# A change to a kernel

A Trainium2 kernel in Tile for eight cores. Each change is traced through the code before it is run; then its result is given, and at the end why.

## The inputs

From the reference program:

~~~python
D_MODEL = 1024
BATCH = 1
SEQ = 512
DEPTH = 1
HEAD_DIM = 64
DSA_HEADS = 8
DSA_Q_RANK = 256
DSA_KV_RANK = 128
IDX_HEADS = 4
IDX_DIM = 64
DSA_TOPK_MAX = 256
MOBA_HEADS = 8
MOBA_BLOCK = 256
MOBA_TOPK = 3
D_FF = 2816
N_MOD = 9
DSA_Q_CHUNK = 128
MOBA_Q_CHUNK = 16
EPS = 1e-6
DSA_WIDTH = DSA_HEADS * HEAD_DIM
MOBA_WIDTH = MOBA_HEADS * HEAD_DIM
IN_SPLITS = (DSA_Q_RANK, DSA_KV_RANK, IDX_DIM, IDX_HEADS, MOBA_WIDTH, MOBA_WIDTH, MOBA_WIDTH, D_MODEL, D_MODEL)
IN_WIDTH = DSA_Q_RANK + DSA_KV_RANK + IDX_DIM + IDX_HEADS + 3 * MOBA_WIDTH + 2 * D_MODEL
kernel_name = "hybrid_dsa_moba_macaron_adaln"
_drawn_inputs = setup_float32
def setup_float32(seed: int = 0) -> dict:
    key = jax.random.key(0)
    ks = jax.random.split(key, 32)
    def nrm(k, shape, scale):
        return jax.random.normal(k, shape, jnp.float32) * scale
    def gain(k, shape):
        return 1.0 + 0.02 * jax.random.normal(k, shape, jnp.float32)
    L = DEPTH
    return {
        "x": nrm(ks[0], (BATCH, SEQ, D_MODEL), 1.0),
        "c": nrm(ks[1], (BATCH, D_MODEL), 1.0),
        "w_ada": nrm(ks[2], (L, D_MODEL, N_MOD * D_MODEL), 0.1 * D_MODEL ** -0.5),
        "b_ada": nrm(ks[3], (L, N_MOD * D_MODEL), 0.01),
        "g_ffn1": gain(ks[4], (L, D_MODEL)),
        "w1_ffn1": nrm(ks[5], (L, D_MODEL, D_FF), D_MODEL ** -0.5),
        "w3_ffn1": nrm(ks[6], (L, D_MODEL, D_FF), D_MODEL ** -0.5),
        "w2_ffn1": nrm(ks[7], (L, D_FF, D_MODEL), D_FF ** -0.5),
        "g_mix": gain(ks[8], (L, D_MODEL)),
        "w_in": nrm(ks[9], (L, D_MODEL, IN_WIDTH), D_MODEL ** -0.5),
        "g_cq": gain(ks[10], (L, DSA_Q_RANK)),
        "g_ckv": gain(ks[11], (L, DSA_KV_RANK)),
        "g_kidx": gain(ks[12], (L, IDX_DIM)),
        "b_kidx": nrm(ks[13], (L, IDX_DIM), 0.01),
        "w_uq": nrm(ks[14], (L, DSA_Q_RANK, DSA_HEADS, HEAD_DIM), DSA_Q_RANK ** -0.5),
        "w_qidx": nrm(ks[15], (L, DSA_Q_RANK, IDX_HEADS, IDX_DIM), DSA_Q_RANK ** -0.5),
        "w_uk": nrm(ks[16], (L, DSA_KV_RANK, DSA_HEADS, HEAD_DIM), DSA_KV_RANK ** -0.5),
        "w_uv": nrm(ks[17], (L, DSA_KV_RANK, DSA_HEADS, HEAD_DIM), DSA_KV_RANK ** -0.5),
        "w_proj_dsa": nrm(ks[18], (L, DSA_WIDTH, D_MODEL), DSA_WIDTH ** -0.5),
        "w_proj_moba": nrm(ks[19], (L, MOBA_WIDTH, D_MODEL), MOBA_WIDTH ** -0.5),
        "w_out": nrm(ks[20], (L, D_MODEL, D_MODEL), D_MODEL ** -0.5),
        "g_ffn2": gain(ks[21], (L, D_MODEL)),
        "w1_ffn2": nrm(ks[22], (L, D_MODEL, D_FF), D_MODEL ** -0.5),
        "w3_ffn2": nrm(ks[23], (L, D_MODEL, D_FF), D_MODEL ** -0.5),
        "w2_ffn2": nrm(ks[24], (L, D_FF, D_MODEL), D_FF ** -0.5),
        "g_final": gain(ks[25], (D_MODEL,)),
    }
def setup_float32(seed=0):
    import zlib
    import numpy as np
    out = dict(_drawn_inputs(seed))
    spreads = {}
    factors = {'g_ffn1': 2.668, 'g_ckv': 8.0, 'b_kidx': 2.989, 'g_ffn2': 7.078, 'g_final': 2.799}
    for name, (base, spread) in spreads.items():
        noise = np.random.default_rng([zlib.crc32(name.encode()), seed]).standard_normal(out[name].shape)
        drawn = base * np.exp(spread * noise) if base else spread * noise
        out[name] = __import__('jax').numpy.asarray(drawn.astype(out[name].dtype))
    for name, factor in factors.items():
        out[name] = (out[name] * factor).astype(out[name].dtype)
    return out
def setup_inputs():
    return {k: jnp.asarray(v).astype(jnp.bfloat16) for k, v in setup_float32(0).items()}
~~~

## The kernel

This version passes the check below. Parts that the changes do not touch are left out, as marked.

~~~python
from contextlib import ExitStack
import numpy as np
import ml_dtypes
import concourse.bass as bass
from concourse import mybir
BF = mybir.dt.bfloat16
F16 = mybir.dt.float16
F32 = mybir.dt.float32
ALU = mybir.AluOpType
ACTF = mybir.ActivationFunctionType
AXX = mybir.AxisListType.X
ALLC = ("core_a", "core_b", "hbm")
S, D, EPS = 512, 1024, 1e-6
NEG = -1e30
N = 256
FT = [(0, 128), (128, 128), (256, 96)]
def input_shard_spec():
    return {
        "w1_ffn1": (None, None, ALLC),
        "w3_ffn1": (None, None, ALLC),
        "w2_ffn1": (None, ALLC, None),
        "w1_ffn2": (None, None, ALLC),
        "w3_ffn2": (None, None, ALLC),
        "w2_ffn2": (None, ALLC, None),
        "w_proj_dsa": (None, None, ALLC),
        "w_proj_moba": (None, None, ALLC),
        "w_out": (None, None, ALLC),
    }
def _consts():
    bf = ml_dtypes.bfloat16
    eye = np.eye(128, dtype=np.float32)
# ... lines 32 to 56 left out
def kernel(tc, ins, outs):
    nc = tc.nc
    V, A, G, T, Y = nc.vector, nc.scalar, nc.gpsimd, nc.tensor, nc.sync
    CT = {k: nc.inline_tensor(v, name="cst_" + k) for k, v in _consts().items()}
# ... lines 61 to 63 left out
    ) as PS:
        def sb(name, shape, dt=BF):
            return P.tile(shape, dt, name=name)
        def wk(name, shape, dt=BF, bufs=2, tag=None):
            return W.tile(shape, dt, name=name, tag=tag or name, bufs=bufs)
        PSB = {"mm": 3, "at": 3, "sm": 2}
        def ps(shape, dt=F32, tag="mm"):
            return PS.tile(shape, dt, name="p_" + tag, tag=tag, bufs=PSB[tag])
        pid_y = Y.partition_id()
        pid_v = V.partition_id()
        def ld(t, src, eng=None):
            (eng or Y).dma_start(out=t, in_=src)
        ra = sb("ra", [88, 128])
# ... lines 77 to 83 left out
        eye, tri = pk[:, 0:128], pk[:, 128:256]
# ... lines 85 to 92 left out
        ld(x[:, 1], xv[:, 1])
        def load_ffn(i, between=lambda: None):
            w1 = wk("w1", [128, 8, 352], bufs=1)
            w3 = wk("w3", [128, 8, 352], bufs=1)
# ... lines 97 to 107 left out
        def load_x():
            ld(x[:, 2], xv[:, 2])
            ld(x[:, 3], xv[:, 3])
# ... lines 111 to 172 left out
        hg2 = [sb(f"hg2_{c}", [128, 8, N + 4]) for c in range(2)]
# ... lines 174 to 187 left out
        ) as cc:
            semi = iter(cc.sems)
            def bcast(dst, src, **how):
                s = next(semi)
                dst = dst if isinstance(dst, bass.AP) else dst[:]
                inc = cc.remote_dma_broadcast_einops(dst, src, remote_sem=s, **how)
                cc.wait_inc(s, inc, acquire=[dst])
            def gather(dst, src):
                bcast(dst, src, repeat="R p f -> S p R f")
            def a2a(dst, src):
                bcast(dst, src, rearrange="R p S f -> S p R f")
            def queued(first, *after):
                for a in after:
                    tc.add_manual_dep(
                        first.ins,
                        a.ins.name,
                        mybir.DependencyInfo(mybir.DependencyClass.Sync, mybir.DependencyReason.DATA),
                        reason="queued",
                    )
            def behind(*ins_):
                es = ExitStack()
                for a in ins_:
                    es.enter_context(tc.issue_after(a.ins))
                return es
            def ts(out, in0, s1, op0, s2=None, op1=None, eng=None):
                kw = {} if op1 is None else {"op1": op1}
                return (eng or V).tensor_scalar(out=out, in0=in0, scalar1=s1, scalar2=s2, op0=op0, **kw)
            def stt(out, in0, s, in1, op0, op1):
                return V.scalar_tensor_tensor(out=out, in0=in0, scalar=s, in1=in1, op0=op0, op1=op1)
            def tt(out, in0, in1, op, eng=None):
                return (eng or V).tensor_tensor(out=out, in0=in0, in1=in1, op=op)
            def split(src, hi, lo, eng=None):
                A.copy(hi, src)
                tt(lo, src, hi, ALU.subtract, eng)
            def rstd_of(ss, n, p, width, name):
                ms = wk("ms" + name, [128, 8], F32)
                ts(ms[:p, :width], ss, 1.0 / n, ALU.mult, EPS, ALU.add)
                r = wk("rs" + name, [128, 8], F32)
                tt(r[:p, :width], ms[:p, :width], mhalf[:p, :width], ALU.pow, G)
                return r
            pr = ps([128, 88], BF, "sm")
# ... lines 229 to 242 left out
                pm = ps([128, n, 2], F32, "sm")
# ... lines 244 to 260 left out
            modA = sb("modA", [128, 16], F32)
            tt(modA[:], gA[:].rearrange("p r i -> p (r i)"), bada[:, 0:16], ALU.add)
            A1 = sb("A1", [128, 8], F32)
            stt(A1[:], modA[:, 8:16], 1.0, vA[:, 8:16], ALU.add, ALU.mult)
            ssx = sb("ssx", [128, 4], F32)
            dxh = sb("dxh", [128, 4, 128])
            dxl = sb("dxl", [128, 4, 128])
            h1 = [wk(f"h1{j}", [128, 8, 512], bufs=3, tag="h") for j in range(2)]
            def norm1(c):
                last_ = None
                for t in (2 * c, 2 * c + 1):
                    junk = wk("ot", [128, 1024])
                    A.activation(junk[:], x[:, t], ACTF.Square, accum_out=ssx[:, t : t + 1])
                r = rstd_of(ssx[:, 2 * c : 2 * c + 2], D, 128, 2, "x")
                for t in (2 * c, 2 * c + 1):
                    dx = wk("dx", [128, 128], F32)
                    ts(dx[:], eye, r[:, t - 2 * c : t - 2 * c + 1], ALU.mult)
                    split(dx[:], dxh[:, t], dxl[:, t])
                o = N * c
                for k in range(8):
                    tag = ("mm", "mm", "mm", "at", "at", "at", "sm", "sm")[k] if c == 0 else "at"
                    pt = ps([128, N], F32, tag)
                    for t in (2 * c, 2 * c + 1):
# ... lines 284 to 293 left out
                    V.tensor_copy(out=h1[0][:, k, o : o + N], in_=hf[:])
                    i_ = tt(h1[1][:, k, o : o + N], hf[:], h1[0][:, k, o : o + N], ALU.subtract, G if k % 3 == 1 else V)
                    if k % 3 != 1:
                        last_ = i_
                return last_, la
            def own_x():
                xo = sb("xo", [128, 4, 128])
                queued(V.tensor_copy(out=xo[:], in_=x[:, :, bass.ds(pid_v * 128, 128)]), dv0)
                xT = wk("xT", [128, 512], F32, 1)
                pt = ps([128, 512], BF, "at")
                for t in range(4):
                    T.transpose(pt[:, 128 * t : 128 * t + 128], xo[:, t], eye)
                V.tensor_copy(out=xT[:], in_=pt[:])
                return xT
            recv = []
            def ffn_act(hs, w, o, n=N, tagb="mm"):
                w1, w3, w2 = w
                nj = len(hs)
                acts = [wk(f"act{j}", [128, 3, n]) for j in range(nj)]
                for f, (fo, m) in enumerate(FT):
                    pa = ps([128, n])
                    pb = ps([128, n], F32, tagb)
                    for k in range(8):
                        for j in range(nj):
                            for pz, ww in ((pa, w1), (pb, w3)):
                                mm = T.matmul(
                                    pz[:m],
                                    lhsT=ww[:, k, fo : fo + m],
                                    rhs=hs[j][:, k, o : o + n],
                                    start=j == 0 and k == 0,
                                    stop=j == nj - 1 and k == 7,
                                )
                    sl = wk("sl", [128, n], F32, 4, "f1")
                    A.activation(sl[:m], pa[:m], ACTF.Tanh, scale=0.5)
                    stt(sl[:m], sl[:m], 1.0, pa[:m], ALU.add, ALU.mult)
                    if nj == 1:
                        recv.append(tt(acts[0][:m, f], pb[:m], sl[:m], ALU.mult))
                    else:
                        af = wk("af", [128, n], F32, 4, "f1")
                        tt(af[:m], pb[:m], sl[:m], ALU.mult)
                        split(af[:m], acts[0][:m, f], acts[1][:m, f], G if f < 2 else V)
                    yield acts, mm
            def ffn_out(acts, w, yr, dt, n=N):
                w2 = w[2]
                nj = len(acts)
                ys = wk("ys", [128, 8, n], dt, 1, "ys" if n == N else "wb")
                q = 256 // n
                for d in range(0, 8, q):
# ... lines 342 to 353 left out
                    if (d // q) % 2:
                        recv.append(A.copy(dst, py[:]))
                    else:
                        recv.append(V.tensor_copy(out=dst, in_=py[:]))
                    if d + q == 4:
                        yield
                a2a(yr, ys[:])
                yield
            def add8(yr, eng=None):
                a4 = wk("a4", [128, 4, N], F32, 1)
                tt(a4[:], yr[:, 0:4], yr[:, 4:8], ALU.add, eng)
                tt(a4[:, 0:2], a4[:, 0:2], a4[:, 2:4], ALU.add, eng)
                recv.append(tt(a4[:, 0], a4[:, 0], a4[:, 1], ALU.add, eng))
                return a4[:, 0]
            def reduce8(yr, n):
                pz = ps([128, n], F32, "at")
                for r in range(8):
                    mm = T.matmul(pz[:], lhsT=eye, rhs=yr[:, r], start=r == 0, stop=r == 7)
                return pz[:], mm
            def send_norm(xt, gain, hg, o, n=N):
                u = n // 128
                sq = wk("sq", [128, N])
                A.activation(sq[:, 0:n], xt[:, o : o + n], ACTF.Square)
                sd = wk("sd%d" % n, [128, n + 2 * u])
                ts(sd[:, 0:n], xt[:, o : o + n], gain, ALU.mult)
                pq = ps([128, u], F32, "sm")
                for t in range(u):
                    T.matmul(pq[:, t : t + 1], lhsT=sq[:, 128 * t : 128 * t + 128], rhs=onec[:], start=True, stop=True)
                V.tensor_copy(out=sd[:, n : n + u], in_=pq[:])
                st = tt(sd[:, n + u : n + 2 * u], pq[:], sd[:, n : n + u], ALU.subtract)
                gather(hg, sd[:])
                return st
            def recv_rstd(hg, n=N):
                u = n // 128
                ss = wk("ss", [128, 2], F32)
                sr = V.tensor_reduce(
                    out=ss[:, 0:u],
                    in_=hg[:, :, n : n + 2 * u].rearrange("p r (u t) -> p t r u", t=u),
                    axis=mybir.AxisListType.XY,
                    op=ALU.add,
                )
                recv.append(sr)
                return rstd_of(ss[:, 0:u], D, 128, u, "h")
            def recv_bcast(hg, c):
                r = recv_rstd(hg[c])
                pb = ps([128, N], F32, "at")
                for t in range(2):
                    dgm = wk("dgm", [128, 128], F32)
                    ts(dgm[:], eye, r[:, t : t + 1], ALU.mult)
                    mm = T.matmul(pb[:, 128 * t : 128 * t + 128], lhsT=onef[:], rhs=dgm[:], start=True, stop=True)
                recv.append(mm)
                return pb
            def apply_norm(hg, c, pb, hT, mi, fast=(1,), pool=(2, 4, 6)):
                o = N * c
                rb = wk("rb", [128, N])
                A.copy(rb[:], pb[:])
                for k in range(8):
                    tmp = wk("tmp", [128, N], BF, 4)
                    tt(tmp[:], hg[c][:, k, 0:N], rb[:], ALU.mult, G if k in pool else V)
                    if k in fast:
                        ts(hT[:, k, o : o + N], tmp[:], modB[:, mi, k : k + 1], ALU.add)
                    else:
                        A.activation(hT[:, k, o : o + N], tmp[:], ACTF.Identity, bias=modB[:, mi, k : k + 1])
            x1 = sb("x1", [128, 512], F32)
            x2 = sb("x2", [128, 512], F32)
            h2 = wk("h2", [128, 8, 512], bufs=3, tag="h")
            zT = sb("zT", [128, 512], F16)
            zz = [sb(f"zz_{c}", [128, 2, 128], F16) for c in range(2)]
            vv = sb("vv", [128, 4, 64])
            gth = [sb(f"gth{i}", [128, 512], F16) for i in range(2)]
            def softmax_t(psc, n, tag, light=False):
                nm = wk("nm" + tag, [128, 1], F32)
                V.tensor_reduce(out=nm[:], in_=psc[:, 0:n], axis=AXX, op=ALU.max, negate=True)
                p = wk("p", [128, 512], F16)
                sm = wk("sm" + tag, [128, 1], F32)
                A.activation(p[:, 0:n], psc[:, 0:n], ACTF.Exp, bias=nm[:], accum_out=sm[:])
                ri = wk("ri" + tag, [128, 1], F32)
                V.reciprocal(out=ri[:], in_=sm[:])
                dgm = wk("dn" + tag, [128, 128], F16)
                ts(dgm[:], eye, ri[:], ALU.mult)
                pp = ps([128, 512], F32, "at")
                for j in range(n // 128):
                    T.matmul(
                        pp[:, 128 * j : 128 * j + 128],
                        lhsT=p[:, 128 * j : 128 * j + 128],
                        rhs=dgm[:],
                        start=True,
                        stop=True,
                    )
                pT = wk("pT", [128, 512], F16)
                h = n // 2
                if light:
                    A.copy(pT[:, 0:n], pp[:, 0:n])
                else:
                    V.tensor_copy(out=pT[:, 0:h], in_=pp[:, 0:h])
                    A.copy(pT[:, h:n], pp[:, h:n])
                return pT
            def dsa_rows(c):
                o = N * c
                a_ = add8(yr1[c])
                row = stt(x1[:, o : o + N], a_, gts[:, 0:1], xT[:, o : o + N], ALU.mult, ALU.add)
                a2a(ho[c], x1[:, o : o + N].rearrange("p (r q) -> p r q", q=32))
                send_norm(x1, gts[:, 3:4], hg2[c], o)
                return row
            def spread(pm, n, name):
                ms = wk("ms" + name, [32, 3], F32)
                d_ = ts(ms[:, 0:n], pm[:], EPS, ALU.add)
                r = wk("rs" + name, [32, 3], F32)
                tt(r[:, 0:n], ms[:, 0:n], mhalf[0:32, 0:n], ALU.pow, G)
                dg_ = wk("dg" + name, [32, 3, 32], F32)
                shp = [32, n, 32]
                tt(
                    dg_[:, 0:n],
                    eye[0:32, 0:32].unsqueeze(1).to_broadcast(shp),
                    r[:, 0:n].unsqueeze(2).to_broadcast(shp),
                    ALU.mult,
                )
                pb = ps([128, n, 32], F32, "sm")
                T.matmul(
                    pb[:].rearrange("p n q -> p (n q)"),
                    lhsT=onef[0:32, :],
                    rhs=dg_[:, 0:n].rearrange("p n q -> p (n q)"),
                    start=True,
                    stop=True,
                )
                return pb, d_
            def dsa_front(c):
                B8 = [128, 8, 32]
                sqo = wk("sqo", B8)
                xs_ = [A.activation(sqo[:], ho[c][:], ACTF.Square)]
                pss = ps([32, 1], F32, "sm")
                for k in range(8):
                    mm = T.matmul(pss[:], lhsT=sqo[:, k], rhs=meanc[:], start=k == 0, stop=k == 7)
                    if k == 0:
                        xs_.append(mm)
                rso, d_ = spread(pss, 1, "o")
                xs_.append(d_)
                hof = wk("hof", B8, F32, 2, "d1")
                tt(hof[:], ho[c][:], A2[:].unsqueeze(2).to_broadcast(B8), ALU.mult)
                tt(hof[:], hof[:], rso[:, 0].unsqueeze(1).to_broadcast(B8), ALU.mult)
                tt(hof[:], hof[:], modB[:, 1, :].unsqueeze(2).to_broadcast(B8), ALU.add)
                hho = wk("hho", [128, 8, 2, 32])
                V.tensor_copy(out=hho[:, :, 0], in_=hof[:])
                tt(hho[:, :, 1], hof[:], hho[:, :, 0], ALU.subtract)
                pd = ps([128, 4, 2, 32], F32, "at")
                for po_, co in ((pd[0:64, 3], 384), (pd[64:128, 3], 384), (pd[:, 2], 256), (pd[:, 0], 0), (pd[:, 1], 128)):
                    for k in range(8):
                        m = 64 if co == 384 else 128
                        T.matmul(po_, lhsT=wd[:, k, co : co + m], rhs=hho[:, k], start=k == 0, stop=k == 7)
                pf = wk("pf", [128, 4, 32], F32)
                V.tensor_reduce(out=pf[:], in_=pd[:].rearrange("p g u q -> p g q u"), axis=AXX, op=ALU.add)
                pmu = ps([128, 32], F32, "sm")
                T.matmul(pmu[:], lhsT=avg64[:], rhs=pf[0:64, 3], start=True, stop=True)
                sq3 = wk("sq3", [128, 4, 32], F32)
                A.activation(sq3[:, 0:3], pf[:, 0:3], ACTF.Square)
                xc = wk("xc", [128, 32], F32)
                tt(xc[:], pf[:, 3], pmu[:], ALU.subtract)
                tt(sq3[:, 3], xc[:], xc[:], ALU.mult)
                pv = ps([32, 3], F32, "sm")
                T.matmul(pv[:, 1:2], lhsT=sq3[:, 2], rhs=avg[:, 1:2], start=True, stop=True)
                for i in range(2):
                    T.matmul(pv[:, 0:1], lhsT=sq3[:, i], rhs=avg[:, 0:1], start=i == 0, stop=i == 1)
                T.matmul(pv[:, 2:3], lhsT=sq3[0:64, 3], rhs=avg[0:64, 2:3], start=True, stop=True)
                rs3, _ = spread(pv, 3, "3")
                kf = wk("kf", [128, 32], F32)
                tt(kf[:], xc[:], rs3[:, 2], ALU.mult)
                ts(kf[:], kf[:], gkb[:, 0:1], ALU.mult, gkb[:, 1:2], ALU.add)
                kh = wk("kh", [128, 32])
                kvs = wk("kvs", [128, 64])
                V.tensor_copy(out=kh[:], in_=kf[:])
                tt(kvs[:, 0:32].bitcast(F16), pf[:, 2], rs3[:, 1], ALU.mult)
                A.copy(kvs[0:64, 32:64], kf[0:64])
                tt(kvs[64:128, 32:64], kf[64:128], kh[64:128], ALU.subtract)
                gather(kvg[c], kvs[:])
                yield xs_
# ... lines 529 to 534 left out
                terms = ((cqh, 0), (cqh, 1), (cql, 0), (cql, 1))
                pq = ps([128, 128], F32, "sm")
                for h in range(4):
                    for i, (cc_, k) in enumerate(terms):
# ... lines 539 to 547 left out
                split(pq[:], qih[:], qil[:])
                pw = ps([64, 4], F32, "sm")
                for hf_ in range(2):
                    for j in range(2):
# ... lines 552 to 559 left out
                wsl = wk("wsl", [64, 4], F32)
                ts(wsl[:], pw[:], 0.0625, ALU.mult)
                yield cqh, cql, qih, qil, wsl
            def dsa_queries(cqh, cql):
                terms = ((cqh, 0), (cqh, 1), (cql, 0), (cql, 1))
                pq = ps([128, 128], F32, "sm")
                for i in range(4):
                    for jj, (cc_, k) in enumerate(terms):
                        T.matmul(
                            pq[:, 32 * i : 32 * i + 32],
                            lhsT=wuq[:, k, 128 * i : 128 * i + 128],
                            rhs=cc_[:, k],
                            start=jj == 0,
                            stop=jj == 3,
                        )
                qhh = wk("qhh", [128, 128])
                qhl = wk("qhl", [128, 128])
                split(pq[:], qhh[:], qhl[:])
                qlf = wk("qlf", [128, 4, 2, 32], F32)
                for j in range(2):
                    pl = ps([128, 128], F32, "sm")
                    b = 64 * j
                    for i in range(4):
                        for jj, qq in enumerate((qhh, qhl)):
                            T.matmul(
                                pl[:, 32 * i : 32 * i + 32],
                                lhsT=wukT[b : b + 64, i],
                                rhs=qq[b : b + 64, 32 * i : 32 * i + 32],
                                start=jj == 0,
                                stop=jj == 1,
                            )
                    A.activation(
                        qlf[:, :, j, :], pl[:].rearrange("p (a q) -> p a q", q=32), ACTF.Identity, scale=gsc[:]
                    )
                qlh = wk("qlh", [128, 256])
                qll = wk("qll", [128, 256])
                split(qlf[:].rearrange("p a j q -> p (a j q)"), qlh[:], qll[:])
                return qlh, qll
            def dsa_select(c, qih, qil, wsl, splits=()):
                w = 128 * (c + 1)
                co = 128 * c
                sc = wk("sc", [64, 256], F32)
                for h in range(4):
                    pr_ = ps([64, 256], F32, "at")
                    for hf_ in range(2):
                        po_ = pr_[32 * hf_ : 32 * hf_ + 32, 0:w]
                        key = kvg[hf_][:, :, 32:64] if c else kvg[0][:, 4 * hf_ : 4 * hf_ + 4, 32:64]
                        for j, qq in enumerate((qih, qil)):
                            mm = T.matmul(po_, lhsT=qq[:, 32 * h : 32 * h + 32], rhs=key, start=j == 0, stop=j == 1)
                            if not (h or hf_ or j):
                                xk = [mm]
                    rl = wk("rl", [64, 256], F32)
                    ra_ = A.activation(rl[:, 0:w], pr_[:, 0:w], ACTF.Relu)
                    last_ = stt(
                        sc[:, 0:w],
                        rl[:, 0:w],
                        wsl[:, h : h + 1],
                        sc[:, 0:w] if h else cau[:, co : co + w],
                        ALU.mult,
                        ALU.add,
                    )
                    if h == 0:
                        xk += [ra_, last_]
                work = wk("work", [64, 256], F32)
                srt = wk("srt", [64, 128], F32)
                for i in range(16):
                    if i in splits:
                        yield xk
                    m8 = srt[:, 8 * i : 8 * i + 8]
                    src = work if i else sc
                    V.max(out=m8, in_=src[:, 0:w])
                    if i < 15:
                        V.match_replace(out=work[:, 0:w], in_to_replace=m8, in_values=src[:, 0:w], imm_value=-3e38)
                s2 = wk("s2", [32, 128], F32)
                V.tensor_copy(out=s2[:], in_=srt[32:64, ::-1])
                tt(s2[:], srt[0:32], s2[:], ALU.max)
                th = wk("th", [64, 1], F32)
                V.tensor_reduce(out=th[0:32], in_=s2[:], axis=AXX, op=ALU.min)
                V.tensor_copy(out=th[32:64], in_=th[0:32])
                msk = wk("msk", [64, 256])
                ts(msk[:, 0:w], sc[:, 0:w], th[:], ALU.is_lt, NEG, ALU.mult)
                tt(msk[:, 0:w], msk[:, 0:w], cau[:, co : co + w], ALU.min)
                yield msk
            def dsa_attend(c, qlh, qll, msk):
                K = 256 * (c + 1)
                w = 128 * (c + 1)
                olT = wk("olT", [128, 256])
                scs = []
                for i in range(2):
                    psc = ps([128, 512], F32, "mm" if c else "at")
                    ps_ = psc[:, 0:K]
                    for j, qq in enumerate((qlh, qll)):
                        T.matmul(ps_, lhsT=qq[:, 128 * i : 128 * i + 128], rhs=zT[:, 0:K], start=j == 0, stop=False)
                    T.matmul(ps_, lhsT=dsl[:, 128 * i : 128 * i + 128], rhs=hl[:, 0:K], start=False, stop=False)
                    scs.append(psc)
                yield
                for i in range(2):
                    for h in range(2):
                        T.matmul(scs[i][:, w * h : w * h + w], lhsT=selh[h], rhs=msk()[:, 0:w], start=False, stop=h == 1)
                for i in range(2):
                    pT = softmax_t(scs[i], K, "d", c == 0)
                    po = ps([128, 128], F32, "sm")
                    for j in range(K // 128):
                        T.matmul(
                            po[:],
                            lhsT=zz[j // 2][:, j % 2],
                            rhs=pT[:, 128 * j : 128 * j + 128],
                            start=j == 0,
                            stop=j == K // 128 - 1,
                        )
                    A.activation(olT[:, 128 * i : 128 * i + 128], po[:], ACTF.Identity, scale=vB[:, 26:27])
                    if i == 0:
                        yield
                pod = ps([128, 128], F32, "sm")
                for h in range(8):
                    b = 64 * (h % 2)
                    T.matmul(
                        pod[b : b + 64, 32 * (h // 2) : 32 * (h // 2) + 32],
                        lhsT=wuv[:, 64 * h : 64 * h + 64],
                        rhs=olT[:, 32 * h : 32 * h + 32],
                        start=True,
                        stop=True,
                    )
                od = wk("od", [128, 128])
                A.copy(od[:], pod[:])
                yield
                gather(dg[c], od[:])
                yield
            def latent_keys(c):
                A.copy(zT[:, N * c : N * c + N].rearrange("p (r q) -> p r q", q=32), kvg[c][:].bitcast(F16)[:, :, 0:32])
                pz = ps([128, 256], F32, "at")
                for j in range(2):
                    T.matmul(
                        pz[:, 128 * j : 128 * j + 128],
                        lhsT=zT[:, N * c + 128 * j : N * c + 128 * j + 128],
                        rhs=eye,
                        start=True,
                        stop=True,
                    )
                A.copy(zz[c][:].rearrange("p a b -> p (a b)"), pz[:])
            def moba(c):
                o = N * c
                pqk = ps([128, N], F32, "at")
                for k in range(8):
                    T.matmul(pqk[:], lhsT=wqkv[:, k, 0:128], rhs=h2[:, k, o : o + N], start=k == 0, stop=k == 7)
                A.activation(qT[0:64, o : o + N], pqk[0:64], ACTF.Identity, scale=0.125)
                A.copy(kT[0:64, o : o + N], pqk[64:128])
                pv = ps([128, 128], F32, "at")
                for t in range(2):
                    for k in range(8):
                        T.matmul(
                            pv[:, 64 * t : 64 * t + 64],
                            lhsT=h2[:, k, o + 128 * t : o + 128 * t + 128],
                            rhs=wqkv[:, k, 128:192],
                            start=k == 0,
                            stop=k == 7,
                        )
                A.copy(vv[:, 2 * c : 2 * c + 2].rearrange("p a b -> p (a b)"), pv[:])
                yield
                oT = wk("oT", [64, N])
                for t in (2 * c, 2 * c + 1):
                    n = 128 * (t + 1)
                    psc = ps([128, 512], F32, "at")
                    if t:
                        T.matmul(
                            psc[:, 0 : n - 128], lhsT=qT[:, 128 * t : n], rhs=kT[:, 0 : n - 128], start=True, stop=True
                        )
                    T.matmul(psc[:, n - 128 : n], lhsT=qT[:, 128 * t : n], rhs=kT[:, n - 128 : n], start=True, stop=False)
                    T.matmul(psc[:, n - 128 : n], lhsT=eye, rhs=tri, start=False, stop=True)
                    pT = softmax_t(psc, n, "m", True)
                    po = ps([64, 128], F32, "sm")
                    for j in range(t + 1):
                        T.matmul(po[:], lhsT=vv[:, j], rhs=pT[:, 128 * j : 128 * j + 128], start=j == 0, stop=j == t)
                    A.copy(oT[:, 128 * t - o : n - o], po[:])
                gather(mg[c], oT[:])
                yield
            def gates(c):
                o = N * c
                for i in range(2):
                    pg = ps([128, N], F32, "at")
                    for k in range(8):
                        T.matmul(
                            pg[:],
                            lhsT=wg[:, k, 128 * i : 128 * i + 128],
                            rhs=h2[:, k, o : o + N],
                            start=k == 0,
                            stop=k == 7,
                        )
                    A.activation(gth[i][:, o : o + N], pg[:], ACTF.Tanh, scale=0.5)
            def mix(c):
                o = N * c
                dgv = dg[c][:].rearrange("p r (a q) -> p r a q", q=32)
                pm = ps([128, N], F32, "at")
                for h in range(8):
                    mm = T.matmul(pm[:], lhsT=wpm[:, h], rhs=mg[c][:, h], start=h == 0, stop=h == 7)
                tm = wk("tm", [128, N], F32)
                st = stt(tm[:], gth[1][:, o : o + N], 1.0, pm[:], ALU.add, ALU.mult)
                yield mm, st
                pd2 = ps([128, N], F32, "at")
                for i in range(4):
                    mm = T.matmul(pd2[:], lhsT=wpd[:, i], rhs=dgv[:, :, i, :], start=i == 0, stop=i == 3)
                td = wk("td", [128, N], F32)
                stt(td[:], gth[0][:, o : o + N], 1.0, pd2[:], ALU.add, ALU.mult)
                yy = wk("yy", [128, N])
                ty = tt(yy[:], tm[:], td[:], ALU.add)
                gather(yg[c], yy[:])
                yield mm, ty
            def out_proj(c):
                o = N * c
                pw = ps([128, N], F32, "at")
                for k in range(8):
                    mm = T.matmul(pw[:], lhsT=wo[:, k], rhs=yg[c][:, k], start=k == 0, stop=k == 7)
                stt(x2[:, o : o + N], pw[:], gts[:, 1:2], x1[:, o : o + N], ALU.mult, ALU.add)
                send_norm(x2, gts[:, 4:5], hg3[c], o)
                return mm
            def last(yr, hg, o, n):
                pz, mm = (yr, None) if n == N else reduce8(yr, n)
                xi = stt(x3[:, o : o + n], pz, gts[:, 2:3], x2[:, o : o + n], ALU.mult, ALU.add)
                z = send_norm(x3, go[:, 2], hg, o, n)
                return (mm, z) if mm else xi
            def store(hg, o, n, tag, r):
                for t in range(n // 128):
                    ot = ots[:, o // 128 + t]
                    for hf in range(2):
                        pt = ps([128, 512], BF, tag)
                        for k in range(4):
                            T.transpose(pt[:, 128 * k : 128 * k + 128], hg[:, 4 * hf + k, 128 * t : 128 * t + 128], eye)
                        if hf:
                            A.activation(ot[:, 512:1024], pt[:], ACTF.Copy, scale=r[:, t : t + 1])
                        else:
                            ts(ot[:, 0:512], pt[:], r[:, t : t + 1], ALU.mult)
                    Y.dma_start(out=outs[0][0, o + 128 * t : o + 128 * t + 128, :], in_=ot)
            dv0, ac0 = norm1(0)
            g = ffn_act(h1, ffn1, 0)
            next(g)
            acts, pe0 = next(g)
            mB, _ = matvec(waB, 7, "mB", (pe0, dv0))
            gather(gB, mB[:])
            for _ in g:
                pass
            with behind(ac0, dv0):
                norm1(1)
            for _ in ffn_out(acts, ffn1, yr1[0], F32):
                pass
            modB = sb("modB", [128, 7, 8], F32)
            tt(
                modB[:].rearrange("p m k -> p (m k)"),
                gB[:].rearrange("p r i -> p (r i)"),
                bada[:, 16:72],
                ALU.add,
            )
            pr = ps([128, 32], BF, "sm")
            queued(T.transpose(pr[:], rb_[:], eye[0:32, 0:32]), dv0)
            vB = sb("vB", [128, 32], F32)
            V.tensor_copy(out=vB[:], in_=pr[:])
# ... lines 815 to 818 left out
            gts = sb("gts", [128, 5], F32)
            ts(gts[:, 0:1], mo[:, 0], 1.0, ALU.add, 0.25, ALU.mult)
            ts(gts[:, 1:2], mo[:, 3], 1.0, ALU.add, 0.5, ALU.mult)
            ts(gts[:, 2:3], mo[:, 6], 1.0, ALU.add, 0.25, ALU.mult)
            stt(gts[:, 3:4], mo[:, 2], 1.0, go[:, 0], ALU.add, ALU.mult)
            stt(gts[:, 4:5], mo[:, 5], 1.0, go[:, 1], ALU.add, ALU.mult)
            A2 = sb("A2", [128, 8], F32)
            stt(A2[:], modB[:, 2, :], 1.0, vB[:, 0:8], ALU.add, ALU.mult)
            gkb = sb("gkb", [128, 2], F32)
            V.tensor_copy(out=gkb[0:64], in_=vB[0:64, 27:29])
            V.tensor_copy(out=gkb[64:128], in_=vB[0:64, 27:29])
            gsc = sb("gsc", [128, 1], F32)
            ts(gsc[:], vB[:, 26:27], 0.125, ALU.mult)
            pkk = ps([128, 512], BF, "at")
            for i in range(4):
                ti = T.transpose(pkk[:, 128 * i : 128 * i + 128], wuk[:, 128 * i : 128 * i + 128], eye)
                if i == 0:
                    queued(ti, dv0)
            wukT = sb("wukT", [128, 4, 128])
            A.copy(wukT[:].rearrange("p a b -> p (a b)"), pkk[:])
            xT = own_x()
            g = ffn_act(h1, ffn1, N)
            acts, _ = next(g)
            row = dsa_rows(0)
            with behind(row):
                next(g)
                next(g)
            f0 = dsa_front(0)
            x0 = next(f0)
            with behind(row, *x0):
                for _ in ffn_out(acts, ffn1, yr1[1], F32):
                    pass
                apply_norm(hg2, 0, recv_bcast(hg2, 0), h2, 1, (1, 4, 7), ())
            cqh0, cql0, *sc0 = next(f0)
            s0 = dsa_select(0, *sc0, splits=(1,))
            m0 = moba(0)
            with behind(*x0):
                next(m0)
            row = dsa_rows(1)
            with behind(row):
                next(s0)
            f1 = dsa_front(1)
            x1_ = next(f1)
            cqh1, cql1, *sc1 = next(f1)
            ffn2, held = load_ffn(2)
            for d_ in held:
                queued(d_, x1_[2])
            h3 = wk("h3", [128, 8, 512], bufs=3, tag="h")
            x3 = wk("x3", [128, 512], F32, 1, "xT")
            with behind(*x1_):
                msk0 = next(s0)
                next(m0)
            s1 = dsa_select(1, *sc1, splits=(0, 9))
            xk = next(s1)
            next(s1)
            with behind(*xk):
                latent_keys(0)
                ql0 = dsa_queries(cqh0, cql0)
                a0 = dsa_attend(0, *ql0, lambda: msk0)
                for _ in a0:
                    pass
                gates(0)
                ql1 = dsa_queries(cqh1, cql1)
                latent_keys(1)
                apply_norm(hg2, 1, recv_bcast(hg2, 1), h2, 1)
                y0 = mix(0)
                next(y0)
                y0 = next(y0)
                a1 = dsa_attend(1, *ql1, lambda: msk1)
                next(a1)
                with behind(*y0):
                    msk1 = next(s1)
                    m1 = moba(1)
                    next(m1)
                    gates(1)
                    o0 = out_proj(0)
                    next(m1)
                    with behind(o0):
                        for _ in a1:
                            pass
                    mix1 = mix(1)
                    next(mix1)
            y1 = next(mix1)
            apply_norm(hg3, 0, recv_bcast(hg3, 0), h3, 4, (1, 4, 7))
            g = ffn_act([h3], ffn2, 0)
            with behind(*y1):
                next(g)
            o1 = out_proj(1)
            with behind(o1):
                for a0, _ in g:
                    pass
                g = ffn_out(a0, ffn2, yr2[0], BF)
                pb3 = recv_bcast(hg3, 1)
                with behind(recv[-2]):
                    next(g)
                with behind(*recv[-2:]):
                    next(g)
            apply_norm(hg3, 1, pb3, h3, 4, (1, 4, 7))
            for a2, _ in ffn_act([h3], ffn2, 256, 128, "at"):
                pass
            g = ffn_act([h3], ffn2, 384, 128, "at")
            next(g)
            y0 = add8(yr2[0], G)
            with behind(recv[-1]):
                for _ in ffn_out(a2, ffn2, yr2h[0], BF, 128):
                    pass
            c2 = recv[-2:]
            with behind(*c2):
                xi = last(y0, hg3[0], 0, N)
            with behind(xi):
                for a3, _ in g:
                    pass
                for _ in ffn_out(a3, ffn2, yr2h[1], BF, 128):
                    pass
            with behind(*recv[-2:]):
                z0 = last(yr2h[0], hg4h[0], 256, 128)
            ots = wk("ots", [128, 4, 1024], BF, 3, "h")
            with behind(*z0):
                r0 = recv_rstd(hg3[0])
            with behind(recv[-1]):
                z1 = last(yr2h[1], hg4h[1], 384, 128)
            with behind(*z1):
                store(hg3[0], 0, N, "mm", r0)
                store(hg4h[0], 256, 128, "at", recv_rstd(hg4h[0], 128))
            store(hg4h[1], 384, 128, "at", recv_rstd(hg4h[1], 128))
~~~

## The check

Each version is built for the chip and then run in the instruction-level simulator with its race detector on. The run must end, and the outputs must be finite and agree with the reference within bounds. A version can fail by a data race, a semaphore race, a deadlock, NaN or inf, wrong values, a read of memory that it has not written, or a refusal by the build. The simulator fills memory that was never written with NaN and refuses most reads of bytes that still belong to an earlier tile. Tile gives a tile its slot at its first write; tiles of one tag take their slots in the order in which the code first writes them, while other ready work may be reordered; a deadlock over slots is found when the kernel is built.

## Change 1, to the kernel above

~~~diff
--- before.py
+++ after.py
@@ -406,7 +406,7 @@
             def apply_norm(hg, c, pb, hT, mi, fast=(1,), pool=(2, 4, 6)):
                 o = N * c
                 rb = wk("rb", [128, N])
-                A.copy(rb[:], pb[:])
+                rc = A.copy(rb[:], pb[:])
                 for k in range(8):
                     tmp = wk("tmp", [128, N], BF, 4)
                     tt(tmp[:], hg[c][:, k, 0:N], rb[:], ALU.mult, G if k in pool else V)
@@ -414,6 +414,7 @@
                         ts(hT[:, k, o : o + N], tmp[:], modB[:, mi, k : k + 1], ALU.add)
                     else:
                         A.activation(hT[:, k, o : o + N], tmp[:], ACTF.Identity, bias=modB[:, mi, k : k + 1])
+                return rc
             x1 = sb("x1", [128, 512], F32)
             x2 = sb("x2", [128, 512], F32)
             h2 = wk("h2", [128, 8, 512], bufs=3, tag="h")
@@ -421,16 +422,19 @@
             zz = [sb(f"zz_{c}", [128, 2, 128], F16) for c in range(2)]
             vv = sb("vv", [128, 4, 64])
             gth = [sb(f"gth{i}", [128, 512], F16) for i in range(2)]
-            def softmax_t(psc, n, tag, light=False):
+            def softmax_t(psc, n, tag, light=False, off=False):
                 nm = wk("nm" + tag, [128, 1], F32)
                 V.tensor_reduce(out=nm[:], in_=psc[:, 0:n], axis=AXX, op=ALU.max, negate=True)
                 p = wk("p", [128, 512], F16)
                 sm = wk("sm" + tag, [128, 1], F32)
                 A.activation(p[:, 0:n], psc[:, 0:n], ACTF.Exp, bias=nm[:], accum_out=sm[:])
-                ri = wk("ri" + tag, [128, 1], F32)
-                V.reciprocal(out=ri[:], in_=sm[:])
                 dgm = wk("dn" + tag, [128, 128], F16)
-                ts(dgm[:], eye, ri[:], ALU.mult)
+                if off:
+                    ts(dgm[:], eye, sm[:], ALU.divide, eng=G)
+                else:
+                    ri = wk("ri" + tag, [128, 1], F32)
+                    V.reciprocal(out=ri[:], in_=sm[:])
+                    ts(dgm[:], eye, ri[:], ALU.mult)
                 pp = ps([128, 512], F32, "at")
                 for j in range(n // 128):
                     T.matmul(
@@ -699,12 +703,13 @@
                 A.copy(zz[c][:].rearrange("p a b -> p (a b)"), pz[:])
             def moba(c):
                 o = N * c
-                pqk = ps([128, N], F32, "at")
+                tg = "mm" if c else "at"
+                pqk = ps([128, N], F32, tg)
                 for k in range(8):
                     T.matmul(pqk[:], lhsT=wqkv[:, k, 0:128], rhs=h2[:, k, o : o + N], start=k == 0, stop=k == 7)
                 A.activation(qT[0:64, o : o + N], pqk[0:64], ACTF.Identity, scale=0.125)
                 A.copy(kT[0:64, o : o + N], pqk[64:128])
-                pv = ps([128, 128], F32, "at")
+                pv = ps([128, 128], F32, tg)
                 for t in range(2):
                     for k in range(8):
                         T.matmul(
@@ -719,14 +724,14 @@
                 oT = wk("oT", [64, N])
                 for t in (2 * c, 2 * c + 1):
                     n = 128 * (t + 1)
-                    psc = ps([128, 512], F32, "at")
+                    psc = ps([128, 512], F32, tg)
                     if t:
                         T.matmul(
                             psc[:, 0 : n - 128], lhsT=qT[:, 128 * t : n], rhs=kT[:, 0 : n - 128], start=True, stop=True
                         )
                     T.matmul(psc[:, n - 128 : n], lhsT=qT[:, 128 * t : n], rhs=kT[:, n - 128 : n], start=True, stop=False)
                     T.matmul(psc[:, n - 128 : n], lhsT=eye, rhs=tri, start=False, stop=True)
-                    pT = softmax_t(psc, n, "m", True)
+                    pT = softmax_t(psc, n, "m", True, c == 1)
                     po = ps([64, 128], F32, "sm")
                     for j in range(t + 1):
                         T.matmul(po[:], lhsT=vv[:, j], rhs=pT[:, 128 * j : 128 * j + 128], start=j == 0, stop=j == t)
@@ -761,7 +766,7 @@
                 td = wk("td", [128, N], F32)
                 stt(td[:], gth[0][:, o : o + N], 1.0, pd2[:], ALU.add, ALU.mult)
                 yy = wk("yy", [128, N])
-                ty = tt(yy[:], tm[:], td[:], ALU.add)
+                ty = tt(yy[:], tm[:], td[:], ALU.add, None if c else G)
                 gather(yg[c], yy[:])
                 yield mm, ty
             def out_proj(c):
@@ -868,36 +873,34 @@
             with behind(*x1_):
                 msk0 = next(s0)
                 next(m0)
-            s1 = dsa_select(1, *sc1, splits=(0, 9))
+            s1 = dsa_select(1, *sc1, splits=(0,))
             xk = next(s1)
-            next(s1)
             with behind(*xk):
+                msk1 = next(s1)
                 latent_keys(0)
                 ql0 = dsa_queries(cqh0, cql0)
+                rc = apply_norm(hg2, 1, recv_bcast(hg2, 1), h2, 1, (), (1, 2, 4, 5, 6, 7))
                 a0 = dsa_attend(0, *ql0, lambda: msk0)
-                for _ in a0:
-                    pass
+                with behind(rc):
+                    for _ in a0:
+                        pass
                 gates(0)
+                m1 = moba(1)
+                next(m1)
                 ql1 = dsa_queries(cqh1, cql1)
                 latent_keys(1)
-                apply_norm(hg2, 1, recv_bcast(hg2, 1), h2, 1)
+                gates(1)
                 y0 = mix(0)
                 next(y0)
                 y0 = next(y0)
+                next(m1)
                 a1 = dsa_attend(1, *ql1, lambda: msk1)
                 next(a1)
-                with behind(*y0):
-                    msk1 = next(s1)
-                    m1 = moba(1)
-                    next(m1)
-                    gates(1)
-                    o0 = out_proj(0)
-                    next(m1)
-                    with behind(o0):
-                        for _ in a1:
-                            pass
-                    mix1 = mix(1)
-                    next(mix1)
+                o0 = out_proj(0)
+                for _ in a1:
+                    pass
+                mix1 = mix(1)
+                next(mix1)
             y1 = next(mix1)
             apply_norm(hg3, 0, recv_bcast(hg3, 0), h3, 4, (1, 4, 7))
             g = ffn_act([h3], ffn2, 0)
~~~

### Trace

1. The hunks, in order.
 - `apply_norm` names its `A.copy(rb[:], pb[:])` as `rc` and returns it.
 - `softmax_t` gains `off`. With it, `dgm` (SBUF, F16, tag `"dn"+tag`) comes from a GpSimd `tensor_scalar` with `ALU.divide`, and no `ri` tile is made.
 - `moba` uses PSUM tag `tg`, which is "mm" for c=1, for `pqk`, `pv` and `psc`; the `softmax_t` call passes `off` as `c == 1`.
 - `mix` puts the `yy` add on GpSimd for c=0.
 - The schedule: `s1` has one split; `msk1` is taken early; `apply_norm(hg2, 1, ...)` moves ahead of `a0` with `fast=()` and `pool=(1,2,4,5,6,7)`; `a0` runs behind `rc`; both halves of `moba(1)` and `gates(1)` move earlier; the blocks behind `y0` and `o0` go.

2. Generator counts come first. `dsa_select(1, ..., splits=(0,))` yields at i=0, then has only the final `yield msk`. The first `next(s1)` gives `xk`; the second, `msk1 = next(s1)`, runs i=0..15 and yields the mask. No third call remains. `xk` is filled at h=0 (matmul, Relu, stt), before the yield. `m1` gets two nexts for two yields, and `y0` gets two. `a1` gets one and is then exhausted by its loop. The lambda for `a1` reads `msk1`, already bound. Every printed name is bound before use.

3. Could two masks collide? `msk` has bufs=2. `msk0` and `msk1` are its two tiles, both written before `a0` reads `msk0`. Each keeps a separate slot. `work`, `srt`, `s2` and `th` also have two slots, and c=0's V chain that fills them finishes without needing anything from `dsa_select(1, ...)`. Closed.

4. The GpSimd divide: `ts(dgm[:], eye, sm[:], ALU.divide, eng=G)`. Operands are `eye` (BF, SBUF), `sm` (F32 [128,1], SBUF) and `dgm` (F16, SBUF). The PSUM ban on GpSimd is not touched. The value is eye/sm: 1/sm on the diagonal, 0/sm = 0 elsewhere. Is sm nonzero? It accumulates exp(score − max), with `nm` the negated row maximum, so at least one term is 1. `A.activation(..., accum_out=sm[:])` writes it before the read. The result is what reciprocal times eye gave, up to rounding. The Trainium skill does not list which ALU operations GpSimd takes; `rstd_of` already sends it `ALU.pow`, a different op. A refusal of divide there is a residual risk that no printed line establishes.

5. The GpSimd add: `tt(yy[:], tm[:], td[:], ALU.add, None if c else G)`. The fifth positional parameter of `tt` is `eng`, so it binds properly. `tm` and `td` are SBUF F32 and `yy` SBUF BF. Both producers are V `stt`s, and Tile inserts the cross-engine waits. The pair returned is `(mm, ty)`; c=0's pair is no longer consumed, and c=1 still returns a V instruction for `behind(*y1)`.

6. `apply_norm` with `pool=(1,2,4,5,6,7)`: GpSimd reads `hg[c][:, k, 0:N]` and `rb`, both SBUF. `pb` in PSUM is read only by `A.copy`. With `fast=()` all eight k take the ACT Identity with bias `modB[:, mi, k]`, the same arithmetic. h2 columns 256..511 are still all written. `tmp` rotates through 4 slots: k=4 waits for k=0's activation, which depends on nothing later. Closed.

7. Does `behind(rc)` make a cycle? The "at" sequence (3 slots) in the block starts with `pz` of `latent_keys(0)`, then `pb`, `scs0`, `scs1`, and then `pp` of a0.
 - Label the slots X, Y, Z in that order of use: pz X, pb Y, scs0 Z, scs1 X, pp Y.
 - `scs1` needs pz's `A.copy` into `zz[0]`, which is outside `behind(rc)` and earlier.
 - `pp` needs `pb` released, that is `rc` done.
 - `rc` needs the two pb matmuls, hence `recv_rstd(hg2[1])`, hence the gather from `dsa_rows(1)`, written long before. None needs an a0 instruction.
 - All ACT instructions of a0 after `rc` is then an edge forward in code order.
 
 The second `pp` takes a slot that scs0 leaves after its first softmax. No cycle.

8. Now "mm" with 3 slots. In order: `pqk` s0, `pv` s1, `psc` for t=2 s2, `psc` for t=3 s0 (after the qT/kT reads of pqk), then a1's `scs0` s1 and `scs1` s2. Does `scs1` wait on anything behind it? It needs the t=2 softmax to have read psc: V max and ACT Exp, both earlier in code. The later ffn2 `pa`, `pb` take s0 and s1, after the a1 softmax on scs0. All forward. [128,512] F32 is 2048 bytes, one bank, so the shapes fit.

9. The accumulation groups in `scs` stay open (`stop=False`) from `next(a1)` across `out_proj(0)`. `pw` there is tag "at", and `pq` in `send_norm` is "sm": other banks. The skill's page on PSUM says a `first_mm` clears only its own bank and quadrants, so the open sums survive. In `moba`, `psc` columns 0..n−128 close before the second start in that bank, and that structure is unchanged.

10. "sm" (2 slots): a0 `po`, `po`, `pod`; then `dsa_queries(1)`; then moba(1) `po` twice; then `send_norm` of `out_proj(0)`; then a1's. Each is evacuated by a copy, split or activation written before the next-but-one. `p` and `pT` go a0, a0, m1, m1, a1, a1, two slots each, each released by matmuls written earlier than the third user.

11. Data order for the moved reads. `moba(1)` reads h2 columns 256..511, written by `apply_norm(hg2, 1)` before it; `gates(1)` likewise. Keys: moba(1) reads kT 0..511, whose lower half moba(0) wrote in `next(m0)`. `vv[:, 0:2]` is also from c=0. a1 reads `zT` 0..511 after `latent_keys(1)`. `mix(1)` reads `gth` upper columns from `gates(1)`, `mg[1]` and `dg[1]`, all gathered before it in code.

12. What do the removed `behind(*y0)` and `behind(o0)` carry? `behind` uses `tc.issue_after`, NoSync queue edges, which are ordering preferences and not the data waits. Data dependencies remain tracked per tile. Gathers now run dg0, yg0, mg1, hg3[0], dg1 instead of dg0, yg0, hg3[0], mg1, dg1. Each takes its own `next(semi)` and waits on that same `s`; the number of gathers is unchanged and every core runs the same order. So no wait can be met by another gather's increment.

13. Could a remote write land in bytes still being read? The allocations of `mg`, `dg`, `yg` and `hg3` are left out, so whether they share bytes is not shown. Each receive names its destination in `acquire=[dst]`, and no printed line turns them into shared storage.

14. Later uses of `recv`: `recv_bcast(hg2, 1)` appends before the ffn2 entries, so `recv[-2]` after `recv_bcast(hg3, 1)` still means the reduction and matmul of that call. Closed.

15. Weighing: slots, closures, generator counts and arithmetic all close. The riskiest new access is the GpSimd divide reading `sm`, closed by the Exp activation with `accum_out=sm[:]`; its legality is the main doubt, followed by slot ordering under `behind(rc)`. The forecast is a pass.

Verdict before the run: it passes the check (chance of passing: 79 in 100).

### Result

The version was refused by the build.

~~~text
AssertionError: tensor_scalar on nc.gpsimd: op0=divide and op1=bypass must each be one of bypass, add, subtract, mult, max, min, is_equal, is_gt, is_ge, is_le, is_lt, the Pool engine's TENSOR_SCALAR op set (neuron-cc: NCC_IXCG966 "Instruction engine check failed (Pool)"; a bit-vector op pair is a Vector-engine-only form there, NCC_IBIR766). not_equal and the bit-vector ops run on nc.vector.tensor_scalar; divide, pow, mod and abs_max on neither engine's tensor_scalar
~~~

## Trying a fix

The message refuses a GpSimd `tensor_scalar` whose op0 is divide; op1=bypass comes from `ts` passing no `op1`, and bypass is in the permitted set. The only printed line of that shape is `ts(dgm[:], eye, sm[:], ALU.divide, eng=G)` in `softmax_t`, added by the change and reached through `moba(1)` with `off` true. Step 4 left this as a doubt; `ALU.pow` in `rstd_of` goes through `tensor_tensor`, so it proves nothing for `tensor_scalar`. Moving the line to the Vector engine would not help, since divide is refused there too. The repair can supply 1/sm as a scalar and scale `eye` by a permitted op. `V.reciprocal` followed by a GpSimd mult does that, and keeps the 128-column diagonal off the Vector engine. No other printed line uses divide.

~~~diff
--- before.py
+++ after.py
@@ -430,10 +430,7 @@
                 A.activation(p[:, 0:n], psc[:, 0:n], ACTF.Exp, bias=nm[:], accum_out=sm[:])
                 dgm = wk("dn" + tag, [128, 128], F16)
-                if off:
-                    ts(dgm[:], eye, sm[:], ALU.divide, eng=G)
-                else:
-                    ri = wk("ri" + tag, [128, 1], F32)
-                    V.reciprocal(out=ri[:], in_=sm[:])
-                    ts(dgm[:], eye, ri[:], ALU.mult)
+                ri = wk("ri" + tag, [128, 1], F32)
+                V.reciprocal(out=ri[:], in_=sm[:])
+                ts(dgm[:], eye, ri[:], ALU.mult, eng=G if off else V)
                 pp = ps([128, 512], F32, "at")
                 for j in range(n // 128):
~~~

Mult is in the set that the message prints, and every operand of it lies in SBUF. The `ri` tag already existed for `moba(0)`, so no space is added, and its two slots are freed by earlier diagonals. The diagonal has the values that it had before the change. What remains is a second fault that the build refusal hid, most likely a slot or queue-order deadlock in the rearranged schedule. Chance of passing: 80 in 100.

The patched version passed the check.

The passing run confirms that the refusal is gone and that no second fault shows in the rearranged schedule; the patched version was not run on a chip. The patch cures the fault for the check and adds no order beyond what the `ri` tile brings, its data dependency and the reuse of its two slots. It gives up one part of the change: for `moba(1)` the reciprocal is back on the Vector engine. `ts` with its default engine would also clear this refusal, giving up the GpSimd diagonal; that form was not run.

## Why change 1 failed

The rule comes from the build's message: a Pool `tensor_scalar` takes only ops from a fixed set, and the test falls on the instruction as it is made; the message names its ops and no operand, slot or order. Before the change `softmax_t` formed the inverse with `V.reciprocal` and scaled `eye` by a Vector mult, so these lines never met that test.

On a chip. The build refuses this version, so no program exists and nothing reaches a chip.

The trace in hindsight. Step 4 went wrong. It reached the right line, verified operands, memory and a nonzero `sm`, then let the op through as "a residual risk that no printed line establishes". The precedent beside it, `rstd_of`, calls `tt`, a `tensor_tensor`, and the new line calls `ts`, a `tensor_scalar`; the first shows nothing about the second.

In the printed parts of the passing kernel no `ts` call uses divide or pow: powers go through `tt` with `mhalf`, and the softmax inverse through `V.reciprocal` followed by a `ts` with mult. That avoidance was a visible warning, though it proves no rule; the permitted set itself had to be known.

Step 15 named the divide's legality as the main doubt and left it open. What it closed, with the `accum_out=sm[:]` write, was only the read of `sm`, which answers who writes the bytes and not whether the op is allowed. It then gave 79. Its other doubt, slot ordering under `behind(rc)`, came to nothing: the patched version keeps that schedule and passes.

Two steps are worded wrongly, without effect on the result. Step 12 calls the edges of `tc.issue_after` preferences; they fix the order on one engine's queue, though they carry no data wait. Step 14 says that `recv[-2]` means the reduction and the matmul; it is the reduction alone, and the matmul is `recv[-1]`.

To carry over. When a change moves a `tensor_scalar` to another engine or gives one a new ALU op, check op0 and op1 against that instruction's own permitted set on that engine; an op accepted by GpSimd's `tensor_tensor` is no evidence for its `tensor_scalar`.
